# A change to a kernel

A Trainium2 kernel in raw Bass. Each change is traced through the code before it is run; then its result is given, and at the end why.

## The inputs

From the reference program:

~~~python
D_MODEL = 1024
BATCH = 1
SEQ = 512
DEPTH = 2
CHUNK = 64
D_FF = 2816
SSD_WIDTH = D_MODEL // 2
SSD_HEAD_DIM = 64
SSD_HEADS = SSD_WIDTH // SSD_HEAD_DIM
SSD_GROUPS = 2
SSD_STATE = 64
SSD_CONV = 4
SSD_CONV_DIM = SSD_WIDTH + 2 * SSD_GROUPS * SSD_STATE
HG_WIDTH = D_MODEL - SSD_WIDTH
HG_HEADS = 8
HG_VAL_HEAD = HG_WIDTH // HG_HEADS
HG_KEY_HEAD = 64
HG_KEY_DIM = HG_HEADS * HG_KEY_HEAD
HG_CHUNK = 16
D_MIX = SSD_WIDTH + HG_WIDTH
D_PROJ = SSD_WIDTH + SSD_CONV_DIM + SSD_HEADS + 2 * HG_KEY_DIM + 2 * HG_WIDTH
NORM_EPS = 1e-6
kernel_name = "hymba_ssd_hgrn2_macaron_trunk"
_drawn_inputs = setup_inputs
def setup_inputs(seed: int = 0) -> dict:
    key = jax.random.key(seed)
    ks = jax.random.split(key, 24)
    f32 = jnp.float32
    def nrm(k, shape, fan_in):
        return jax.random.normal(k, shape, f32) * (fan_in ** -0.5)
    def gain(k, shape):
        return 1.0 + 0.05 * jax.random.normal(k, shape, f32)
    u = jax.random.uniform(ks[11], (DEPTH, SSD_HEADS), f32)
    dt0 = jnp.exp(u * (jnp.log(0.1) - jnp.log(0.001)) + jnp.log(0.001))
    dt_bias = dt0 + jnp.log(-jnp.expm1(-dt0))
    return {
        "x": jax.random.normal(ks[0], (BATCH, SEQ, D_MODEL), f32),
        "ffn1_norm": gain(ks[1], (DEPTH, D_MODEL)),
        "ffn1_w_gate": nrm(ks[2], (DEPTH, D_MODEL, D_FF), D_MODEL),
        "ffn1_w_up": nrm(ks[3], (DEPTH, D_MODEL, D_FF), D_MODEL),
        "ffn1_w_down": nrm(ks[4], (DEPTH, D_FF, D_MODEL), D_FF),
        "mix_norm": gain(ks[5], (DEPTH, D_MODEL)),
        "w_in": nrm(ks[6], (DEPTH, D_MODEL, D_PROJ), D_MODEL),
        "ssd_conv_w": nrm(ks[7], (DEPTH, SSD_CONV, SSD_CONV_DIM), SSD_CONV),
        "ssd_conv_b": 0.02 * jax.random.normal(ks[8], (DEPTH, SSD_CONV_DIM), f32),
        "ssd_dt_bias": dt_bias,
        "ssd_a_log": jnp.log(jax.random.uniform(ks[9], (DEPTH, SSD_HEADS), f32, 1.0, 16.0)),
        "ssd_d": gain(ks[10], (DEPTH, SSD_HEADS)),
        "ssd_norm_w": gain(ks[12], (DEPTH, SSD_WIDTH)),
        "hg_lb_logits": 0.5 * jax.random.normal(ks[13], (DEPTH, HG_KEY_DIM), f32),
        "hg_norm_w": gain(ks[14], (DEPTH, HG_VAL_HEAD)),
        "w_out": nrm(ks[15], (DEPTH, D_MIX, D_MODEL), D_MIX),
        "ffn2_norm": gain(ks[16], (DEPTH, D_MODEL)),
        "ffn2_w_gate": nrm(ks[17], (DEPTH, D_MODEL, D_FF), D_MODEL),
        "ffn2_w_up": nrm(ks[18], (DEPTH, D_MODEL, D_FF), D_MODEL),
        "ffn2_w_down": nrm(ks[19], (DEPTH, D_FF, D_MODEL), D_FF),
        "final_norm": gain(ks[20], (D_MODEL,)),
    }
def setup_inputs(seed=0):
    import zlib
    import numpy as np
    out = dict(_drawn_inputs(seed))
    spreads = {}
    factors = {'ssd_conv_b': 2.851}
    for name, (base, spread) in spreads.items():
        noise = np.random.default_rng([zlib.crc32(name.encode()), seed]).standard_normal(out[name].shape)
        drawn = base * np.exp(spread * noise) if base else spread * noise
        out[name] = __import__('jax').numpy.asarray(drawn.astype(out[name].dtype))
    for name, factor in factors.items():
        out[name] = (out[name] * factor).astype(out[name].dtype)
    return out
~~~

## The kernel

This version passes the check below. Parts that the changes do not touch are left out, as marked.

~~~python
import numpy as np
import concourse.bass as bass
from concourse import mybir
from concourse.alu_op_type import AluOpType as ALU
from contextlib import ExitStack
F32 = mybir.dt.float32
F32R = mybir.dt.float32r
I32 = mybir.dt.int32
ACT = mybir.ActivationFunctionType
AX = mybir.AxisListType
P = 128
DEPTH = 2
T = 512
TC = T // P
D = 1024
KD = D // P
FF = 2816
NJ = FF // P
SSD_W = 512
GN = 128
NP = 4
HALF = 64
CH = 16
CT = P // CH
CREF = CH // 2 - 1
EPS = 1e-6
BIG = 8e37
MAGIC = float(0x5F3759DF - 2 ** 22 - 2 ** 30)
NS = 4
BW = KD * P
UP_BLOCKS = 2 * NJ
DN_PIECES = [(0, 8), (8, 15), (15, 22)]
DN_BLOCKS = KD * len(DN_PIECES)
PROJ = ([("f", 0), ("f", 1), ("f", 2), ("f", 3), ("q", 0)]
        + [("q", 1), ("B", 0), ("q", 2), ("C", 0), ("q", 3), ("g", 0)]
        + [(k, p) for p in range(NP) for k in ("xs", "z")]
        + [("g", 1), ("g", 2), ("g", 3)])
NPROJ = len(PROJ)
AT = {kp: n for n, kp in enumerate(PROJ)}
TURNS = [None, AT["B", 0], AT["C", 0], AT["g", 0]]
SCORES = [AT["q", 1], AT["q", 2], AT["q", 3], AT["xs", 0]]
OUTS = [AT["B", 0], AT["C", 0], AT["g", 0], AT["z", 0]]
VALUES_AFTER = 4
VALUES = 4
PBLOCKS = []
for _n, (_kind, _) in enumerate(PROJ):
    PBLOCKS += [(_n, 0, 4), (_n, 4, 8)] if _kind in ("B", "C") else [(_n, 0, 8)]
    if _n == VALUES_AFTER:
        PBLOCKS += [(-1, 2 * _i, 2 * _i + 2) for _i in range(VALUES)]
def mix_row(n, k0=0):
    if n < 0:
        return VALUES_AFTER + 1 + k0 // 2
    return n + VALUES * (n > VALUES_AFTER)
MIX_ROWS = NPROJ + VALUES
MIX0 = UP_BLOCKS + DN_BLOCKS
OUT0 = MIX0 + len(PBLOCKS)
FFN2 = OUT0 + KD
W = FFN2 + UP_BLOCKS + DN_BLOCKS
assert W % NS == 0 and MIX0 % NS == 0 and FFN2 % NS == 0
LAST_BLOCK = {n: MIX0 + i for i, (n, _, _) in enumerate(PBLOCKS)}
VALUES0 = MIX0 + PBLOCKS.index((-1, 0, 2))
assert VALUES0 + VALUES - 1 == LAST_BLOCK[-1]
WN = 0
CW = WN + 3 * KD
CB = CW + 6 * 4
SN = CB + 6
DC = SN + NP
HN = DC + NP
DTB = HN + 1
NEGA = DTB + 8
NIN = NEGA + 8
LB = NIN
OLB = LB + NP
NCOL = OLB + NP
CONV_B, CONV_C = 4, 5
LW = BW // 2
OUT_PIECES = [(half, c) for half in range(2) for c in range(TC)]
OUT_BANKS = (0, 1, 2, 3, 4, 5, 7, 6)
# ... lines 79 to 85 stand in the diff
        self.sem, self.per, self.first = sem, per, before + credit + 1
    def upto(self, l, k):
        return l * self.per + (k + self.first)
class Steps:
    def __init__(self, eng, sem):
        self.eng, self.sem, self.base, self.n = eng, sem, 0, 0
    def did(self, ins):
        ins.then_inc(self.sem, 1)
        self.n += 1
    def settle(self):
        self.eng.wait_ge(self.sem, self.base + self.n)
def trunk_kernel(nc, x_cols, cols, first_norm, logits, lead, up1, dn1, mix, dt_in, up2, dn2, out):
    ctx = ExitStack()
    with ctx:
        def sb(name, shape, dt=F32, at=ctx):
            return at.enter_context(nc.sbuf_tensor(name, shape, dt))
        def ev(name, per=0, before=0, credit=0):
            return Event(ctx.enter_context(nc.semaphore(name)), per, before, credit)
        par = sb("par", [P, NCOL])
        par_all = sb("par_all", [P, DEPTH, NCOL])
        first = sb("first", [P, KD])
        lg = sb("lg", [P, DEPTH, NP])
        lt = sb("lt", [P, 3, NP])
        lp = sb("lp", [P, DEPTH, NP])
        spare = sb("spare", [1, 1])
        rt = sb("rt", [P, TC])
        rh = sb("rh", [P, TC * 8])
        rg = sb("rg", [P, TC])
        headsum = sb("headsum", [P, NP * 8])
        dtw = sb("dtw", [P, KD, 8])
        ones = sb("ones", [P, 1])
        pick2 = sb("pick2", [P, 8], F32R)
        ROW = 4 * T
        gap = -((nc.sbuf_base + 31) // 32 * 32) % ROW // 4
        if gap:
            sb("pad", [P, gap])
        assert nc.sbuf_base % ROW == 0, nc.sbuf_base
        hhi = sb("hhi", [P, KD, T], F32R)
        hlo = sb("hlo", [P, KD, T], F32R)
        S0 = 28 * 1024
        REGION = S0 + 62 * 1024
        base = nc.sbuf_base
        arena = sb("arena", [P, REGION // 4])
        raw = sb("raw", [P, NS, BW])
        whi = sb("whi", [P, NS, BW], F32R)
        wlo = sb("wlo", [P, NS, BW], F32R)
        x = sb("x", [P, KD, T])
        r = sb("r", [P, T])
        acbs = sb("acbs", [P, T], F32R)
        acc = sb("acc", [P, T])
        sq = sb("sq", [P, T])
        g2 = sb("g2", [P, 2, T])
        u2 = sb("u2", [P, 2, T])
        ident = sb("ident", [P, P])
        causal = sb("causal", [P, P])
        keep16 = sb("keep16", [P, T])
        def place(name, shape, kib, dt=F32, start=0):
            assert start + kib * 1024 + 4 * int(np.prod(shape[1:])) <= REGION, name
            return nc.alloc_sbuf_tensor_at(name, shape, dt, offset=base + start + int(kib * 1024))
        ahi = place("ahi", [P, NJ, T], 0, F32R)
        alo = place("alo", [P, NJ, T], 44, F32R)
        stage = place("stage", [P, TC, D], 0)
        sq8 = place("sq8", [P, KD, T], 72)
        b = place("b", [P, NP, T], 0)
        cf = place("cf", [P, T], 8)
        bt = place("bt", [P, TC, P], 10)
        cbm = place("cbm", [P, 2, TC, P], 12)
        wg = place("wg", [P, KD, 32], 10)
        dtq = place("dtq", [P, T], 8)
        ahl = place("ahl", [P, TC, P], 16, F32R)
        dts = place("dts", [P, 2, TC, 8], 18)
        wend = place("wend", [P, TC, 8], 18.5)
        xr = place("xr", [P, T + 3], 19)
        th = place("th", [P, 2, T], 23.25)
        def put(name, shape, kib, dt=F32):
            return place(name, shape, kib, dt, S0)
        bf = put("bf", [P, T], 0)
        km = put("km", [P, NP, T], 4)
        e1 = [put(f"e1_{i}", [P, T], kib) for i, kib in enumerate((12, 50))]
        e2 = [put(f"e2_{i}", [P, T], kib) for i, kib in enumerate((14, 52))]
# ... lines 166 to 175 left out
        hs = put("hs", [P, TC - 1, HALF], 46)
# ... lines 177 to 193 left out
        sqb = put("sqb", [P, T], 58)
        hsq = put("hsq", [P, T], 44)
        hrow = put("hrow", [P, T], 46, F32R)
        hpick = put("hpick", [P, 2 * NP, HALF], 50, F32R)
# ... lines 198 to 203 left out
        def bank(i):
            return ps[:, i, :]
# ... lines 206 to 244 left out
        dve_step = ctx.enter_context(nc.semaphore("dve_step"))
        proj_out = ev("proj_out", NPROJ, credit=3)
# ... lines 247 to 321 left out
        group_norm = ev("group_norm", 2)
# ... lines 323 to 375 left out
        def _(pool):
# ... lines 377 to 379 left out
            made(pool.memset(ident[:], 0.0), 1)
            made(pool.affine_select(out=ident[:], in_=ident[:], compare_op=ALU.not_equal, fill=1.0, base=0,
                                    pattern=[[-1, P]], channel_multiplier=1), 2)
            made(pool.memset(ones[:], 1.0), 3)
# ... lines 384 to 389 left out
            made(pool.memset(headsum[0:HALF, 0:31:10], 1.0), 9)
            made(pool.memset(headsum[HALF:P, 1:32:10], 1.0), 10)
# ... lines 392 to 410 left out
        def _(act):
# ... lines 412 to 443 left out
            with act.Fori(0, DEPTH) as l:
# ... lines 445 to 487 left out
                def conv_src(t):
                    return {"B": bf[:], "C": cf[:]}[t] if isinstance(t, str) else xs[:, t % 2, :]
# ... lines 490 to 518 left out
                def ssd_sq(p):
# ... lines 520 to 524 left out
                    do(y_sq, sqb[:] if p % 2 else sq[:], y2[:, p % 3, :], ACT.Square)
# ... lines 526 to 575 left out
                for n, (kind, pr) in enumerate(PROJ):
# ... lines 577 to 644 left out
                    if kind == "z":
# ... lines 646 to 649 left out
                        if pr == 0:
                            do(hpick_made, hpick[:], pick2[:].bitcast(F32).unsqueeze(2).to_broadcast([P, 2 * NP, HALF]),
# ... lines 652 to 678 left out
        def _(dve):
# ... lines 680 to 682 left out
            def rsqrt(e, rms, bk, at, n, scale, in_rms=False, to_bank=False):
                src, minus_half, tmp = (bank(bk)[:, at + i * n:at + i * n + n] for i in range(3))
                did(ts(minus_half, rms[:] if in_rms else src, -0.5 * scale, -0.5 * EPS, ALU.mult, ALU.add))
                settle()
                did(ts(rms[:].bitcast(I32), minus_half.bitcast(I32), -0.5, MAGIC, ALU.mult, ALU.add))
                for step in range(3):
                    settle()
                    did(tt(tmp, minus_half, rms[:], ALU.mult))
                    settle()
                    did(tt(tmp, tmp, rms[:], ALU.mult))
                    settle()
                    if step < 2:
                        did(stt(rms[:], tmp, 1.5, rms[:], ALU.add, ALU.mult))
                    else:
                        stt(src if to_bank else rms[:], tmp, 1.5, rms[:], ALU.add, ALU.mult).then_inc(e.sem, 1)
# ... lines 698 to 717 left out
            def token_sums(bk, dst):
                did(dve.tensor_reduce(dst[:], in_tiles(bank(bk)), AX.X, ALU.add))
                settle()
            def norm(l, ph):
                dve.wait_ge(norm_sum.sem, norm_sum.upto(l, ph))
                token_sums(NORM, rt)
                rsqrt(norm_rms, rt, NORM, 0, TC, 1.0 / D, True)
# ... lines 725 to 732 left out
            did(tt(pick2[:], ident[:, 0:8], ident[:, 32:40], ALU.add))
# ... lines 734 to 759 left out
            with dve.Fori(0, DEPTH) as l:
                own.base, own.n = l * DVE_STEPS + ahead, 0
# ... lines 762 to 791 left out
                def ffn(c, wb, k0, gain0):
# ... lines 793 to 810 left out
                    else:
                        did(dve.memset(first[:, 0:1], EPS))
                        settle()
                        for m in range(KD):
                            ins = ts(gain_diag(m), ident[:], col(gain0 + m), None, ALU.mult)
# ... lines 816 to 887 left out
                def convolve(t):
                    dst = {"B": bf[:], "C": cf[:]}[t] if isinstance(t, str) else xs[:, t % 2, :]
# ... lines 890 to 900 left out
                def conv_out(t):
                    dst = {"B": bf[:], "C": cf[:]}[t] if isinstance(t, str) else xs[:, t % 2, :]
# ... lines 903 to 967 left out
                    times(p, qs[:, p % 2, :], e3[p % 2][:], to_q, slice(1, TC), slice(0, CT))
                def hg_mask(p):
                    if p >= 2:
                        ready(o_done, p - 2)
                    for h in range(2):
                        ready(score, 2 * p + h)
                        alone()
                        made(score_masked, dve.copy_predicated(
                            in_tiles(sm[:, p % 2, h, :]),
                            causal[:].bitcast(I32).unsqueeze(1).to_broadcast([P, TC, P]),
                            in_tiles(bank(5 + h))))
                def hg_states(p):
                    ready(contrib, p)
                    did(dve.tensor_copy(hs[:, 0, :], bank(3)[:, 0:HALF]))
                    for c in range(1, TC - 1):
                        settle()
                        ins = stt(hs[:, c, :], hs[:, c - 1, :], dtile[:, TC * p + c:TC * p + c + 1],
                                  bank(3)[:, HALF * c:HALF * c + HALF], ALU.mult, ALU.add)
                        if c < TC - 2:
                            did(ins)
                        else:
                            made(state, ins)
                def cb_mask():
                    for g in range(2):
                        ready(cb_copied, g)
                        did(tt(cbm[:, g], cbm[:, g], causal[:].unsqueeze(1).to_broadcast([P, TC, P]), ALU.mult))
                def by_head(ap, p):
                    return ap[:, :, 2 * p:2 * p + 2].unsqueeze(3).to_broadcast([P, TC, 2, HALF])
                def ends():
                    ready(last_sums)
                    made(to_end, tt(wend[:], in_heads(2), dts[:, 1], ALU.subtract))
                def end_weights():
                    ready(to_end_exp)
                    did(tt(wend[:], wend[:], dts[:, 0], ALU.mult))
                def ssd_inputs(p):
                    xtok = bank(3).rearrange("p (c h n) -> p c h n", c=TC, h=2)
                    ready(x_tok, p)
                    if p == 0:
                        settle()
                    made(xde_made, tt(xde[:].rearrange("p c (h n) -> p c h n", h=2), xtok,
                                      by_head(wend[:], p), ALU.mult))
                    if p:
                        ready(y_done, p - 1)
                    made(xdt_made, tt(xdt[:].rearrange("p c (h n) -> p c h n", h=2), xtok,
                                      by_head(dts[:, 0], p), ALU.mult))
                def ssd_main(p):
                    g = p // 2
                    gg = slice(HALF * g, HALF * g + HALF)
                    for h in range(2):
                        ready(sums_exp, 2 * p + h)
                        made(cx_made, tt(cx[gg, h, :], cf[gg, :], eh[gg, h, :], ALU.mult))
                    for h in range(2):
                        ready(seg_exp, 2 * p + h)
                        made(lm_made, tt(in_tiles(lm[:, h, :]), in_tiles(lm[:, h, :]), cbm[:, g], ALU.mult))
                def ssd_states(p):
                    g = p // 2
                    gg = slice(HALF * g, HALF * g + HALF)
                    ready(s_contrib, p)
                    did(dve.tensor_copy(st[gg, 1, :], bank(6)[gg, 0:P]))
                    for c in range(2, TC):
                        for h in range(2):
                            hh = slice(HALF * h, HALF * h + HALF)
                            if h == 0:
                                settle()
                            ins = stt(st[gg, c, hh], st[gg, c - 1, hh], eh[gg, h, c * P - P + P - 1:c * P - P + P],
                                      bank(6)[gg, (c - 1) * P + HALF * h:(c - 1) * P + HALF * h + HALF],
                                      ALU.mult, ALU.add)
                            if c == TC - 1 and h == 1:
                                made(s_state, ins)
                            else:
                                did(ins)
                def ssd_gate(p):
                    ready(y_done, p)
                    if p == 3:
                        ready(ssd_low, 0)
                    did(stt(y2[:, p % 3, :], xs[:, p % 2, :], col(DC + p), bank(7), ALU.mult, ALU.add))
                    settle()
                    made(y_gated, tt(y2[:, p % 3, :], y2[:, p % 3, :], zs[:, p % 2, :], ALU.mult))
                def group_add(g):
                    ready(y_sq, 2 * g + 1)
                    made(y_added, tt(sqb[:], sqb[:], sq[:], ALU.add))
                def group_rsqrt(g):
                    ready(group_sum, g)
                    rsqrt(group_norm, rg, 6, 0, TC, 1.0 / (SSD_W // 2))
                def ssd_norm(p):
                    ready(group_spread, p // 2)
                    made(ssd_y, stt(y2[:, p % 3, :], y2[:, p % 3, :], col(SN + p), bank(7), ALU.mult, ALU.mult))
                def ssd_lo(p):
                    ready(ssd_high, p)
                    made(ssd_low, tt(slo[:, p, :], y2[:, p % 3, :], shi[:, p, :].bitcast(F32), ALU.subtract))
                def head_parts():
                    by_head = bank(7)[:, 0:TC * 8].rearrange("p (c h) -> p c h", c=TC)
                    ready(head_norm)
                    did(dve.tensor_copy(ahl[:, :, 0:8], by_head))
                    settle()
                    made(head_split, tt(ahl[:, :, 32:40], by_head, ahl[:, :, 0:8].bitcast(F32), ALU.subtract))
                def hg_norm(p, bk):
                    ready(head_spread, p)
                    made(head_used, stt(b[:, p, :], b[:, p, :], col(HN), bank(bk), ALU.mult, ALU.mult))
                    ready(head_used, p)
                def hg_gate(p):
                    ready(tanh_used, TANHS.index(("g", p)))
                    made(hg_y, tt(b[:, p, :], b[:, p, :], gs[:, p % 2, :], ALU.mult))
                def hg_lo(p):
                    ready(hg_high, p)
                    if p == 3:
                        ready(group_sum, 1)
                    made(hg_low, tt(olo[p][:], b[:, p, :], ohi[:, p, :].bitcast(F32), ALU.subtract))
                did(dve.memset(xr[:, 0:3], 0.0))
                did(dve.memset(f2[:].rearrange("p a j -> p (a j)"), 1.0))
                did(dve.memset(dq[:, :, 0], 0.0))
                did(dve.memset(dk[:, :, CT - 1], 0.0))
                did(dve.memset(df[0][:, :, CT // 2 - 1], 0.0))
                did(dve.memset(df[1][:, :, 0], 0.0))
                did(ts(first8[:], keep16[:, 0:2 * NP * TC * CT:2], -1.0, 1.0, ALU.mult, ALU.add))
                did(ts(first4[:], keep16[:, 0:4 * NP * TC * CT // 2:4], -1.0, 1.0, ALU.mult, ALU.add))
                norm_copy(l, 1)
                settle()
                for n, (kind, pr) in enumerate(PROJ):
                    if n != AT["q", 0]:
                        evac(n)
                    if n == AT["f", 1]:
                        dt_first()
                    if n == AT["f", 2]:
                        dt_rest()
                        log_gate(0)
                        log_gate(1)
                    if kind == "f":
                        gate_bound(pr)
                    if n == AT["f", 3]:
                        hg_dist(0)
                        gate_key(0)
                        gate_key(1)
                        dt_out()
                        log_gate(2)
                        log_gate(3)
                        gate_key(2)
                        gate_key(3)
                        ends()
                    if n == AT["q", 0]:
                        evac(n)
                        hg_k(0)
                        hg_tables()
                        settle()
                        key_levels(0)
                        q_silu(0)
                        hg_q(0)
                        query_levels(0)
                        hg_dist(1)
                        hg_k(1)
                        ready(cleared)
                    if n in (AT["q", 1], AT["q", 2], AT["q", 3]):
                        hg_mask(pr - 1)
                        hg_states(pr - 1)
                        if pr > 1:
                            hg_k(pr)
                        key_levels(pr)
                        q_silu(pr)
                        hg_q(pr)
                        query_levels(pr)
                    if kind in ("B", "C"):
                        p = 2 if kind == "B" else 3
                        hg_dist_first(p)
                        convolve(kind)
                        hg_dist_end(p)
# ... lines 1133 to 1138 stand in the diff
                            hg_mask(3)
                            hg_states(3)
                        if pr == 3:
                            group_add(0)
                        if pr:
                            ssd_states(pr - 1)
                        convolve(pr)
                        if pr == 2:
                            hg_norm(0, 3)
                        conv_out(pr)
                        if pr == 0:
                            cb_mask()
                        if pr == 2:
                            hg_gate(0)
                            hg_lo(0)
                        if pr == 3:
                            hg_norm(1, 3)
                    if kind == "z":
                        ready(proj_out, n)
                        if pr == 0:
                            end_weights()
                        if pr == 3:
                            group_rsqrt(0)
                        ssd_inputs(pr)
                        silu(("z", pr), g2[:, 0, :], zs[:, pr % 2, :])
                        if pr:
                            ssd_gate(pr - 1)
                        ssd_main(pr)
                        if pr == 0:
                            ready(head_sum)
                            did(dve.tensor_reduce(rh[:].rearrange("p (c h) -> p c h", c=TC), in_groups(7), AX.X, ALU.add))
                            settle()
                            rsqrt(head_norm, rh, 7, 0, TC * 8, 1.0 / HALF, True, True)
                            head_parts()
                    if n == AT["g", 1]:
                        ssd_states(3)
                        ssd_norm(0)
                        ssd_norm(1)
                        ready(proj_out, n)
                        silu(("g", 1), g2[:, 0, :], gs[:, 1, :])
                        hg_gate(1)
                        hg_norm(2, 3)
                        hg_norm(3, 4)
                        hg_lo(1)
                    if n == AT["g", 2]:
                        ready(proj_out, n)
                        silu(("g", 2), g2[:, 0, :], gs[:, 0, :])
                        ssd_lo(0)
                        ssd_lo(1)
                        ssd_gate(3)
                        hg_gate(2)
                        group_add(1)
                        hg_lo(2)
                silu(("g", 3), g2[:, 0, :], gs[:, 1, :])
                hg_gate(3)
                group_rsqrt(1)
                hg_lo(3)
                ssd_norm(2)
                ssd_norm(3)
                ssd_lo(2)
                ssd_lo(3)
                for m in range(KD):
                    def mixed(m):
                        ready(blk, OUT0 + m)
                        return stt(x[:, m, :], bank(MIXED[m]), 1.0, x[:, m, :], ALU.mult, ALU.add)
                    residual(l, KD + m, col(WN + KD + m), mixed)
                ffn(1, FFN2, 2 * KD, WN + 2 * KD)
                assert own.n == DVE_STEPS, own.n
            own.base, own.n = ahead + DEPTH * DVE_STEPS, 0
            dve.wait_ge(last_log.sem, 1)
            minus_half, tmp = (bank(NORM)[:, i * TC:i * TC + TC] for i in (1, 2))
            did(ts(minus_half, bank(NORM)[:, 0:TC], -0.5 / D, -0.5 * EPS, ALU.mult, ALU.add))
            dve.wait_ge(last_exp.sem, 1)
            settle()
            did(tt(tmp, minus_half, rt[:], ALU.mult))
            settle()
            did(tt(tmp, tmp, rt[:], ALU.mult))
            settle()
            stt(rt[:], tmp, 1.5, rt[:], ALU.add, ALU.mult).then_inc(norm_rms.sem, 1)
            dve.wait_ge(norm_rms.sem, norm_rms.upto(DEPTH, 0))
# ... lines 1219 to 1223 left out
        def _(pe):
            mm = pe.matmul
            pe.wait_ge(r_set.sem, 1)
            for _ in range(6):
                mm(bank(7)[:, 0:192], r[:, 0:P], r[:, 0:192], start=True, stop=True)
            pe.wait_ge(consts.sem, 10)
            def products(dst, q, piece, moving, start, stop):
                s = slice(piece * P, piece * P + P)
                mh, ml = moving
                mm(dst, whi[:, q, s], mh, start=start, stop=False)
                mm(dst, whi[:, q, s], ml, start=False, stop=False)
                return mm(dst, wlo[:, q, s], mh, start=False, stop=stop)
            def norm_products(l, ph):
                pe.wait_ge(x_sum.sem, x_sum.upto(l, KD * ph - 1))
                for c in range(TC):
                    last = mm(bank(NORM)[:, c:c + 1], acc[:, c * P:(c + 1) * P], ones[:, 0:1],
                              start=True, stop=True)
                last.then_inc(norm_sum.sem, 1)
            def norm_turns(l, ph):
                pe.wait_ge(x_sum.sem, x_sum.upto(l, KD * ph - 1))
                for c in range(TC):
                    last = pe.transpose(bank(NORM)[:, c * P:(c + 1) * P], acc[:, c * P:(c + 1) * P], ident[:])
                last.then_inc(norm_sum.sem, 1)
            def spread(e, dst, rms):
                for c in range(TC):
                    last = pe.transpose(dst[:, c * P:(c + 1) * P], rms[:, c:c + 1].to_broadcast([P, P]), ident[:])
# ... lines 1250 to 1255 left out
            with pe.Fori(0, DEPTH) as l:
# ... lines 1257 to 1327 left out
                def cols_of(c):
                    return slice(c * P, (c + 1) * P)
                def values(i, w):
                    q = w % NS
                    for c in range(TC):
                        for kk in range(2):
                            k = 2 * i + kk
                            rows = slice(kk * T, kk * T + T)
                            mm(bank(4 + c), hhi[:, k, cols_of(c)], whi[:, q, rows], start=k == 0, stop=False)
                            mm(bank(4 + c), hlo[:, k, cols_of(c)], whi[:, q, rows], start=False, stop=False)
                            last = mm(bank(4 + c), hhi[:, k, cols_of(c)], wlo[:, q, rows],
                                      start=False, stop=k == KD - 1)
                    last.then_inc(blk.sem, 1)
                def dt_products():
                    ready(dt_w)
                    for k in range(KD):
                        g = 32 * (k % 4)
                        last = mm(bank(7)[g:g + 32, :], wg[:, k, :], x[:, k, :], start=k < 4, stop=k >= 4)
                    last.then_inc(dt_raw.sem, 1)
                def dt_select():
                    ready(dt_copied)
                    for c in range(TC):
                        last = pe.transpose(bank(3)[:, cols_of(c)], dtq[:, cols_of(c)], ident[:])
                    last.then_inc(dt_tokens.sem, 1)
                def dt_cumulate():
                    ready(dt_made)
                    mm(bank(3)[:, TC * 8:2 * TC * 8], causal[:], dts[:, 1].rearrange("p c h -> p (c h)"),
                       start=True, stop=True).then_inc(dt_sums.sem, 1)
                def chunk_ends():
                    ready(dt_tok)
                    mm(bank(3)[:, 2 * TC * 8:3 * TC * 8], ident[:, P - 1:P].to_broadcast([P, P]),
                       dts[:, 1].rearrange("p c h -> p (c h)"), start=True, stop=True).then_inc(last_sums.sem, 1)
                def sums_turn():
                    ready(to_end)
                    for c in range(TC):
                        last = pe.transpose(bank(3)[:, cols_of(c)], ahl[:, c, :].bitcast(F32), ident[:])
                    last.then_inc(acb_turned.sem, 1)
                def b_turn():
                    ready(tanh_used, TANHS.index(("cv", "B")))
                    for c in range(TC):
                        last = pe.transpose(bank(4)[:, cols_of(c)], bf[:, cols_of(c)], ident[:])
                    last.then_inc(b_turned.sem, 1)
                def cb_products():
                    ready(tanh_used, TANHS.index(("cv", "C")))
                    ready(score_masked, 5)
                    for c in range(TC):
                        for g in range(2):
                            gg = slice(HALF * g, HALF * g + HALF)
                            last = mm(bank(5 + g)[:, cols_of(c)], bf[gg, cols_of(c)], cf[gg, cols_of(c)],
# ... lines 1377 to 1379 left out
                def hg_turn(p):
# ... lines 1381 to 1385 left out
                    for c in range(TC - 1):
                        last = pe.transpose(bank(3)[:, cols_of(c)], ks[:, cols_of(c)], ident[:])
# ... lines 1388 to 1396 left out
                def hg_scores(p):
                    def scores(c, h, s0, t0, n, keys, queries):
                        c0 = c * P
                        hh = slice(HALF * h, HALF * h + HALF)
                        return mm(bank(5 + h)[s0:s0 + n, c0 + t0:c0 + t0 + n],
# ... lines 1402 to 1420 left out
                def value(p, c, h):
                    return vt[:, c, P * p + HALF * h:P * p + HALF * h + HALF]
                def hg_contribs(p):
                    ready(kd_tok, p)
                    for c in range(TC - 1):
                        for h in range(2):
                            hh = slice(HALF * h, HALF * h + HALF)
                            last = mm(bank(3)[hh, HALF * c:HALF * c + HALF], kdt[:, c, hh], value(p, c, h),
# ... lines 1429 to 1433 left out
                def hg_outs_inside(p):
# ... lines 1435 to 1437 left out
                    for c in range(TC):
                        for h in range(2):
                            hh = slice(HALF * h, HALF * h + HALF)
                            mm(bank(7)[hh, cols_of(c)], value(p, c, h), sm[:, p % 2, h, cols_of(c)],
# ... lines 1442 to 1445 left out
                def hg_outs_before(p):
                    for c in range(1, TC):
                        for h in range(2):
                            hh = slice(HALF * h, HALF * h + HALF)
                            last = mm(bank(7)[hh, cols_of(c)], hs[hh, c - 1, :], qs[hh, p % 2, cols_of(c)],
                                      start=False, stop=c == TC - 1, skip_group_check=True)
                    last.then_inc(o_done.sem, 1)
                def ssd_turn(p):
                    ready(tanh_used, TANHS.index(("cv", p)))
                    ready(dt_tok)
                    if p == 0:
                        ready(state, NP - 1)
                        ready(score_masked, 2 * NP - 1)
                        ready(acb_split)
                        ready(to_end)
                    elif p in (2, 3):
                        ready(head_used, p - 2)
                    if p:
                        ready(xde_made, p - 1)
                        ready(seg, TC * 2 * p - 1)
                    for c in range(TC):
                        last = pe.transpose(bank(3)[:, cols_of(c)], xs[:, p % 2, cols_of(c)], ident[:])
                    last.then_inc(x_tok.sem, 1)
                    for h in range(2):
                        k = 2 * p + h
                        mm(bank(4 + h), pick2[:, k:k + 1].to_broadcast([P, P]), acbs[:],
                           start=True, stop=True).then_inc(sums.sem, 1)
                def ssd_contribs(p):
                    gg = slice(HALF * (p // 2), HALF * (p // 2) + HALF)
                    ready(xde_made, p)
                    if p:
                        ready(s_state, p - 1)
                    if p == 1:
                        ready(head_rows)
                    if p == 3:
                        ready(group_norm, 0)
                    for c in range(TC - 1):
                        last = mm(bank(6)[gg, cols_of(c)], bt[:, c, gg], xde[:, c, :], start=True, stop=True)
                    last.then_inc(s_contrib.sem, 1)
                def ssd_outs(p):
                    gg = slice(HALF * (p // 2), HALF * (p // 2) + HALF)
                    ready(s_state, p)
                    ready(lm_made, 2 * p + 1)
                    if p == 0:
                        ready(head_split)
                    elif p < 3:
                        ready(y_gated, p - 1)
                    else:
                        ready(ssd_y, 1)
                    for c in range(TC):
                        for h in range(2):
                            hh = slice(HALF * h, HALF * h + HALF)
                            mm(bank(7)[hh, cols_of(c)], xdt[:, c, hh], lm[:, h, cols_of(c)],
                               start=c == 0, stop=False, skip_group_check=True)
                    for c in range(1, TC):
                        for h in range(2):
                            hh = slice(HALF * h, HALF * h + HALF)
                            last = mm(bank(7)[hh, cols_of(c)], st[gg, c, hh], cx[gg, h, cols_of(c)],
                                      start=False, stop=c == TC - 1, skip_group_check=True)
                    last.then_inc(y_done.sem, 1)
                def head_sums():
                    ready(o_out, 2 * NP - 1)
                    for p in range(NP):
                        last = mm(bank(7)[32 * p:32 * p + 8, :], headsum[:, 8 * p:8 * p + 8], km[:, p, :],
                                  start=True, stop=True)
                    last.then_inc(head_raw.sem, 1)
                def head_select():
                    ready(head_copied)
                    for c in range(TC):
                        last = pe.transpose(bank(7)[:, cols_of(c)], hsq[:, cols_of(c)], ident[:])
                    last.then_inc(head_sum.sem, 1)
                def head_turn():
                    ready(head_split)
                    ready(s_state, 0)
                    for c in range(TC):
                        last = pe.transpose(bank(6)[:, cols_of(c)], ahl[:, c, :].bitcast(F32), ident[:])
                    last.then_inc(head_turned.sem, 1)
                def head_spreads(p, bk):
                    ready(head_rows)
                    ready(hpick_made)
                    ready(xde_made, min(p + 1, 3))
                    ready(xdt_made, min(p + 1, 3))
                    ready(seg, TC * 2 * (min(p + 1, 3) + 1) - 1)
                    mm(bank(bk), hpick[:, 2 * p:2 * p + 2, :].rearrange("r h m -> r (h m)"), hrow[:],
                       start=True, stop=True).then_inc(head_spread.sem, 1)
                def group_sums(g):
                    ready(y_added, g)
                    ready(s_state, g + 2)
                    for c in range(TC):
                        last = mm(bank(6)[:, c:c + 1], sqb[:, cols_of(c)], ones[:, 0:1], start=True, stop=True)
                    last.then_inc(group_sum.sem, 1)
                def group_spreads(g):
                    ready(group_norm, g)
                    ready(y_gated, 2 + g)
                    spread(group_spread, bank(7), rg)
                for i, (n, k0, k1) in enumerate(PBLOCKS):
                    w = MIX0 + i
                    ready(split, w)
                    if n < 0:
                        values(k0 // 2, w)
                        if k0 == 0:
                            chunk_ends()
                        if k0 == 4:
                            sums_turn()
                        if k1 == KD:
                            hg_turn(0)
                        continue
                    if k0 == 0:
                        ready(proj_out, n - 3)
                    for k in range(k0, k1):
                        norm_steps(1, n, k)
                        if k == KD - 1 and n in SCORES:
                            hg_scores_ready(SCORES.index(n))
                        if k == KD - 1 and n in OUTS:
                            hg_outs_before_ready(OUTS.index(n))
                        if k == KD - 1 and n == AT["g", 0]:
                            ready(b_tok)
                        if k == 3 and n == AT["xs", 1]:
                            head_select()
                        if k == 5 and n == AT["z", 1]:
                            head_turn()
                        last = products(bank(n % 3), w % NS, k - k0, h_tile(k), k == 0, k == KD - 1)
                    last.then_inc(blk.sem, 1)
                    if k1 < KD:
                        continue
                    if n in SCORES:
                        hg_scores(SCORES.index(n))
                        hg_contribs(SCORES.index(n))
                    if n in OUTS:
                        hg_outs(OUTS.index(n))
                    if n in TURNS:
                        hg_turn(TURNS.index(n))
                    if n == AT["C", 0]:
                        b_turn()
                    if n == AT["g", 0]:
                        cb_products()
                    if n == AT["f", 0]:
                        dt_products()
                    if n == AT["f", 1]:
                        dt_select()
                    if n == AT["f", 3]:
                        dt_cumulate()
                    if n == 18:
                        group_sums(0)
                    if n in (14, 16, 18, 20):
                        ssd_outs((n - 14) // 2)
                    if n in (12, 14, 16, 18):
                        ssd_turn((n - 12) // 2)
                    if n in (13, 15, 17, 19):
                        ssd_contribs((n - 13) // 2)
                    if n == AT["z", 0]:
                        head_sums()
                    if n == 15:
                        head_spreads(0, 3)
                    if n == 17:
                        head_spreads(1, 3)
                    if n == 19:
                        head_spreads(2, 3)
                        head_spreads(3, 4)
                        group_spreads(0)
                SOON, LATE = (0, 1, 4, 5, 6), (7, 2, 3)
                def out_products(m, ks):
                    w = OUT0 + m
                    for k in ks:
                        if m == 0:
                            if k < NP:
                                ready(ssd_low, k)
                            else:
                                ready(hg_low, k - NP)
                        moving = ((shi[:, k, :], slo[:, k, :]) if k < NP
                                  else (ohi[:, k - NP, :], olo[k - NP][:]))
                        last = products(bank(MIXED[m]), w % NS, k, moving, k == SOON[0], k == LATE[-1])
                    return last
# ... lines 1619 to 1637 left out
            def turn(i, tiles):
                half, c = OUT_PIECES[i]
                for m in tiles:
                    j = m - half * (KD // 2)
                    last = mm(bank(OUT_BANKS[i])[:, j * P:(j + 1) * P], x[:, m, c * P:(c + 1) * P], gain_diag(m),
# ... lines 1643 to 1658 left out
def kernel(**inputs):
# ... lines 1660 to 1676 left out
    cols = np.concatenate([
# ... lines 1678 to 1680 left out
        tile_cols(np.repeat(a["ssd_d"], HALF, axis=1)),
# ... lines 1682 to 1709 left out
~~~

## The check

Each version is built for the chip and then run in the instruction-level simulator with its race detector on. The run must end, and the outputs must be finite and agree with the reference within bounds. A version can fail by a data race, a semaphore race, a deadlock, NaN or inf, wrong values, a read of memory that it has not written, or a refusal by the build. The simulator fills memory that was never written with NaN and refuses most reads of bytes that still belong to an earlier tile. The race detector takes semaphore waits and drains, with what follows from them, as order. Queue order serves between TensorE's matmuls and transposes, except in the row-tile case below; on another engine it does not order a compute instruction's write after an earlier compute instruction's read, whatever the distance. It also counts as data races, when nothing orders them, two engines on one PSUM bank and 32-partition quadrant, reads included; two matmuls from different row tiles of one tiling mode into one bank and quadrant; and two Pool instructions in which different Q7 cores both read or both write the same 16 partitions, the cores being counted from each operand's start partition. A wait on an engine's compute instruction covers its earlier compute instructions. Most reads of SBUF or PSUM bytes last written under another tensor's name are refused, padding included.

## Change 1, to the kernel above

~~~diff
--- before.py
+++ after.py
@@ -79,7 +79,7 @@
 OUT_FRONT, OUT_BACK = (1, 2, 5, 7), (3, 4, 6, 8)
 TANHS = ([("q", 0), ("q", 1), ("cv", "B"), ("q", 2), ("cv", "C"), ("q", 3), ("g", 0)]
          + [x for p in range(NP) for x in (("cv", p), ("z", p))] + [("g", 1), ("g", 2), ("g", 3)])
-DVE_STEPS = 168
+DVE_STEPS = 169
 CONVS = ["B", "C", 0, 1, 2, 3]
 class Event:
     def __init__(self, sem, per=0, before=0, credit=0):
@@ -1133,6 +1133,7 @@
                         conv_out(kind)
                     if n == AT["g", 0]:
                         ready(proj_out, n)
+                        did(dve.tensor_copy(bf[HALF:P, :], cf[0:HALF, :]))
                         silu(("g", 0), g2[:, 0, :], gs[:, 0, :])
                     if kind == "xs":
                         if pr == 0:
~~~

### Trace

1. The diff has two hunks.
 - `DVE_STEPS = 168` becomes 169. This constant feeds `own.base` and the closing assertion.
 - In the DVE loop, the branch `n == AT["g", 0]` gains `did(dve.tensor_copy(bf[HALF:P, :], cf[0:HALF, :]))` between `ready(proj_out, n)` and `silu(("g", 0), ...)`. It reads SBUF `cf` partitions 0-63, writes SBUF `bf` partitions 64-127 (512 fp32 each), and increments `dve_step` by one.

2. Does the step count still hold? `did` does `self.n += 1`, and the copy runs once per trip of `Fori(0, DEPTH)`, because `g,0` occurs once in `PROJ`. So 168 + 1 = 169, `assert own.n == DVE_STEPS` holds, and the base for l=1 is 169 + `ahead`. The count closes.

3. Is the operand form legal? Both are fp32 in SBUF with 512 elements. The input covers 64 partitions from 0 and the output 64 from 64. There is one tensor input, so the two-input quadrant hazard of the Trainium skill's VectorE page does not arise. No PSUM is touched. This closes.

4. Who wrote `cf[0:64]`? `conv_out("C")` has `dst = cf[:]`, under that name. `PROJ` indices: f 0-3, q0 4, q1 5, B 6, q2 7, C 8, q3 9, g0 10, xs0 11, z0 12. DVE runs `conv_out("C")` at n=8 and the whole q3 branch at n=9 before n=10. That branch holds `hg_states(2)`, which calls `settle()` for c=1 and c=2, and settle waits for every counted step so far. The body of `conv_out` is left out, but its value is the one PE reads after `tanh_used`. The bytes are written before the read.

5. Who reads `bf[64:128]` after it becomes B's convolved value? There are two printed PE readers.
 - `b_turn()` at n=8: `pe.transpose(bank(4)..., bf[:, cols_of(c)], ident[:])`.
 - `cb_products()` at n=10: `mm(bank(5 + g)[:, cols_of(c)], bf[gg, ...], cf[gg, ...]`. For g=1, `gg` is 64:128, exactly the overwritten partitions, for c = 0..3.

6. Is `b_turn` finished before the copy? PE issues it after block 8, then issues blocks 9 and 10. During block 10 at k=7, PE executes `ready(b_tok)`, the event for the copied transposes, and the `blk` increment of block 10 follows on PE. The copy follows `ready(proj_out, 10)`, an event for the evacuated projection, which in turn needs block 10. That reader is ordered before the copy.

7. Is `cb_products` ordered before the copy? For n=10 PE does `last.then_inc(blk.sem, 1)` first; then, since 10 = `OUTS[2]`, `hg_outs(2)`; since 10 = `TURNS[3]`, `hg_turn(3)`; and only then `cb_products()`. The projection's evacuation can begin at the `blk` increment, so `proj_out` for 10 says nothing about instructions PE issues later.

8. Does something else hold DVE back? DVE's wait on these products is `ready(cb_copied, g)` in `cb_mask()`, called at xs0 (n=11) after `conv_out(0)`, so it comes later than the copy. The lines that produce `proj_out` are left out; an unusual order placing the `cb` copy before the evacuation of block 10 would order it, but no printed line shows that, and the `blk` order on PE points the other way.

9. Does PE wait for the copy instead? `cb_products` waits on `tanh_used` for `("cv", "C")` and on `score_masked` 5. Index 5 is h=1 of `hg_mask(2)`, run by DVE in the q3 branch at n=9. Both are met by DVE work before the copy, so neither covers it. The DVE write and the PE read of `bf[64:128, :]` have no printed order in either direction.

10. What would the values be? If the copy lands first, group 1's product becomes C of group 0 against C of group 1 rather than B against C, and `cbm[:, 1]` enters `ssd_main(2)` and `ssd_main(3)` through `lm`. That is finite but wrong. If it lands late, `bf` has no further printed reader in that layer. Outcome depends on timing, which is the mark of a race.

11. Weighing: count, legality and source bytes hold. The fault is the unordered write of `bf` partitions 64-127 on DVE against the `cb_products` reads for g=1. The race detector should report it before any output comparison; wrong values rank second. The forecast is a data race.

Verdict before the run: it fails with a data race (chance of passing: 5 in 100).

### Result

The version failed with a data race.

~~~text
RaceCondition: Single-core race (core 0)
WRITE(bf_64) without proper synchronization with prior op READ(bf_64) which is PE instruction #2326, but this WRITE is only synchronized with PE instructions through #2307.
Prior Instruction I-6617 :  PE Matmult out=[dt.float32@ps_set+3072:[[4096, 128], [1, 128]]] in=[dt.float32@cf_54_set+32768:[[512, 64], [1, 128]], dt.float32@bf_64_set+32768:[[512, 64], [1, 128]]] start_tensor_calc=True stop_tensor_calc=True tile_size=(64, 128) tile_position=(64, 0) 
Current Instruction I-3362 : DVE TensorCopy wait:S[proj_out]>=R[DVE_tmp_3359] out=[dt.float32@bf_64_set+32768:[[512, 64], [1, 512]]] in=[dt.float32@cf_54_set:[[512, 64], [1, 512]]]  update:S[dve_step]++1
~~~

## Trying a fix

Steps 7 and 8 found this: the copy writes `bf_64` from partition 64, synchronized with PE only through #2307, while `Matmult` #2326 is a group 1 read in `cb_products`. A repair can wait for `cb_copied` 1 first; after `convolve(0)` it also precedes the `conv_out(0)` signal that later PE work takes.

~~~diff
--- before.py
+++ after.py
@@ -1134,5 +1134,4 @@
                     if n == AT["g", 0]:
                         ready(proj_out, n)
-                        did(dve.tensor_copy(bf[HALF:P, :], cf[0:HALF, :]))
                         silu(("g", 0), g2[:, 0, :], gs[:, 0, :])
                     if kind == "xs":
@@ -1145,4 +1144,7 @@
                             ssd_states(pr - 1)
                         convolve(pr)
+                        if pr == 0:
+                            ready(cb_copied, 1)
+                            did(dve.tensor_copy(bf[HALF:P, :], cf[0:HALF, :]))
                         if pr == 2:
                             hg_norm(0, 3)
~~~

`cb_copied` 1 follows the group 1 products, so the last printed reader of `bf` is ordered before the write. The copy still runs once a layer, and 169 holds. The earlier wait would deadlock only if the left-out ACT order puts that copy behind something needing `conv_out(0)`, which is unlikely. A left-out tensor over the bytes of `bf` is the other risk; standing before `conv_out(0)` lessens it. A pass is likely. Chance of passing: 84 in 100.

The patched version passed the check.

The pass confirms that at its new place the copy is ordered after the group 1 products, that the count of 169 holds, and that the left-out ACT order does not deadlock; it was not run on a chip. The patch cures the fault and keeps the copy. DVE now waits for `cb_copied` before `conv_out(0)`, earlier than in `cb_mask()`. After `cb_mask()` no new wait would be needed for the group products, but that place is untested, and left-out tensors over the bytes of `bf` could matter there.

## Why change 1 failed

The rule is the race detector's: a write on one engine has to be ordered after another engine's earlier read of the same bytes, and an event covers only the work before its increment. Before the change, no printed DVE line wrote `bf` under that name between the group products and the next layer.

A chip would be exposed too: the Trainium skill's architecture page says that the engines run in parallel and that unsynced access to one memory is a real hazard. The wrong values were not run.

The trace in hindsight. Steps 7 and 9 decided it and hold: the `blk` increment comes before `cb_products()`, and PE waits for nothing of the copy. Step 8 left open an unusual order in the left-out lines behind `proj_out`; the result rules it out. Step 8 also named the wait that the patched version uses, `ready(cb_copied, g)`. Step 10's wrong values needed an early copy, and in the patched version the copy comes after the group 1 products. Who increments `proj_out`, `cb_copied` and `tanh_used` rests on left-out lines.

To carry over. When a write into a buffer is added behind a block's completion event, list every reader of that buffer that another engine issues after that block's increment. An event covers only what precedes its increment, so a later matmul in the same loop trip must be covered by some other order, such as a wait on its own event or on one that follows it.
